# A change to a kernel

A Trainium2 kernel in raw Bass. Each change is traced through the code before it is run; then its result is given, and at the end why.

## The inputs

From the reference program:

~~~python
D_MODEL = 1024
BATCH = 1
SEQ = 256
DEPTH = 1
GRID_W = 64
CTX_LEN = 256
CHUNK = 64
GLA_HEADS = 4
GLA_DK = 64
GLA_DV = 128
GLA_GATE_RANK = 16
GLA_GATE_TAU = 16.0
RET_HEADS = 4
RET_DK = 128
RET_DV = 128
RET_GAMMA_EXP0 = 5
ROPE_BASE = 10000.0
N_EXPERTS = 16
EC_CAPACITY_FACTOR = 2
EXPERT_FF = 1408
N_ADA = 6
EPS = 1e-6
GLA_QK = GLA_HEADS * GLA_DK
GLA_V = GLA_HEADS * GLA_DV
RET_QK = RET_HEADS * RET_DK
RET_V = RET_HEADS * RET_DV
MIX_WIDTH = GLA_V + RET_V
IN_WIDTHS = (GLA_QK, GLA_QK, GLA_V, 2 * GLA_GATE_RANK, GLA_V, RET_QK, RET_QK, RET_V, RET_V)
IN_WIDTH = sum(IN_WIDTHS)
IN_SPLIT_POINTS = tuple(int(p) for p in np.cumsum(IN_WIDTHS)[:-1])
F32 = jnp.float32
DEPTH_2 = 2
D_MIX = D_MODEL
N_MIXERS = 4
GROUP_W = D_MIX // N_MIXERS
N_PARTS = 10
D_IN = N_PARTS * GROUP_W
CONV_A_K = 31
DIFF_HEADS = 4
DIFF_DQK = GROUP_W // (2 * DIFF_HEADS)
DIFF_DV = 2 * DIFF_DQK
ROPE_HALF = DIFF_DQK // 2
Q_BLOCK = 128
CHUNK_2 = 128
SG_GROUPS = 4
CONV_D_K = 3
def setup_inputs(seed=0):
    out = dict(first_inputs(seed))
    for name, value in second_inputs(seed + 1).items():
        if name != "x":
            out[name + "_2"] = value
    return out
def setup_inputs(seed=0):
    import zlib
    import numpy as np
    out = dict(_drawn_inputs(seed))
    spreads = {}
    factors = {'norm1_w': 4.676,
     'gla_gate_b': 5.121,
     'gla_norm_w': 8.0,
     'ret_norm_w': 7.799,
     'norm2_w': 5.976,
     'conv_a_b_2': 8.0,
     'ln_a_g_2': 7.263,
     'ln_a_b_2': 64.0,
     'lam_q1_2': 4.025,
     'lam_k1_2': 5.82,
     'lam_q2_2': 8.0,
     'lam_k2_2': 8.0,
     'subln_g_2': 7.027,
     'sg_ln_g_2': 7.622,
     'sg_ln_b_2': 64.0,
     'sg_b_2': 7.55,
     'norm2_g_2': 3.54}
    for name, (base, spread) in spreads.items():
        noise = np.random.default_rng([zlib.crc32(name.encode()), seed]).standard_normal(out[name].shape)
        drawn = base * np.exp(spread * noise) if base else spread * noise
        out[name] = jnp.asarray(drawn.astype(out[name].dtype))
    for name, factor in factors.items():
        out[name] = (out[name] * factor).astype(out[name].dtype)
    return out
~~~

## The kernel

This version passes the check below. Parts that the changes do not touch are left out, as marked.

~~~python
from contextlib import ExitStack
import numpy as np
import concourse.bass as bass
from concourse import mybir
F32 = mybir.dt.float32
F32R = mybir.dt.float32r
ACT = mybir.ActivationFunctionType
ALU = mybir.AluOpType
AX = mybir.AxisListType
P = 128
T = 256
N2 = 2 * T
D = 1024
KT = D // P
# ... lines 15 to 25 left out
DQ = 32
# ... lines 27 to 97 left out
def build(nc, ap, out):
    with ExitStack() as ctx:
        TOTAL = 53003
        big = ctx.enter_context(nc.sbuf_tensor("big", [P, TOTAL], F32))
        PB = [ctx.enter_context(nc.psum_tensor(f"bank{i}", [P, 512], F32))[:, :] for i in range(8)]
        BIG_AT = nc.sbuf_base - 4 * TOTAL
        sems = {}
        def S(name):
            if name not in sems:
                sems[name] = ctx.enter_context(nc.semaphore(name))
            return sems[name]
        names2, pers = offsets([("resid", KT * N2), ("h", KT * N2), ("c0", C0_N), ("cR", C1_N), ("v0", V0_N),
                                ("wr", KT * E), ("csil", 2 * KT * 32), ("modv", 3 * 96), ("asc", 6 * 16),
                                ("rs", N2), ("rm", 16)])
# ... lines 112 to 135 left out
        rs = pers_view("rs", N2)
        rm = pers_view("rm", 16)
        w_sq, eps_t = rm[:, 0:8], rm[:, 8:9]
# ... lines 139 to 195 left out
        MSLOT = 3 * D
# ... lines 197 to 200 left out
        B3R, b3r_end = offsets([
            ("htm", 2 * D), ("sel", 2 * E * CAP), ("aff", 32), ("sm", 8), ("m8", 8), ("mk", 32), ("pos", 32)], b3_end)
# ... lines 203 to 243 left out
        BC, bc_end = offsets([
            ("qf", 512), ("uf", 512), ("sv", 512), ("bg", 512), ("tg", 512), ("tc", 512), ("glu", 2 * (T + 30)),
            ("cx", 2 * (T + 2)), ("E", 1024), ("WT", T), ("s4", 64), ("rs", 768)], b3_end)
# ... lines 247 to 253 left out
        c_E, c_WT, c_s4, c_rs = cc("E", 2, 2, T), cc("WT", T), cc("s4", 64), cc("rs", 3, T)
# ... lines 255 to 260 left out
        C_TILES = [("A", "gate", 0), ("A", "gate", 1), ("D", "val", 0), ("D", "val", 1), ("A", "q", 0), ("A", "q", 1),
                   ("A", "k", 0), ("A", "k", 1), ("A", "v", 0), ("A", "cg", 0), ("A", "cg", 1), ("D", "xin", 0),
                   ("D", "xin", 1), ("A", "u", 0), ("A", "u", 1), ("A", "sv", 0), ("A", "bg", 0), ("A", "bg", 1)]
# ... lines 264 to 293 left out
        htm_hi = parts32r("htm_hi", B3R["htm"][0], 2, D)
# ... lines 295 to 329 left out
        def w_unit(n):
# ... lines 331 to 333 left out
            return slot(MLP_SLOT[2 + c], 4, D)[:, :, q * 256:(q + 1) * 256]
# ... lines 335 to 362 left out
                ins.then_inc(S(name), 1)
                eng.wait_ge(S(name), n[0])
            return link
        def bc(a, axis, shape):
            return a.unsqueeze(axis).to_broadcast(shape)
        def proj1_pairs():
            s = float(P) ** -0.5
            def fm(dst, m, func=None):
                return (P, T, None, m % 2 * P, "A", dst[:, m, :], func)
            def tm(dst, p):
                return [(P, 512, 2 * x, 0, "D", dst[:, 2 * x:2 * x + 2, p * 256:(p + 1) * 256], None)
                        for x in range(2)]
            out = [[fm(gq, m, 0.125) for m in range(2)],
                   tm(gktm, 0) + [fm(gk, m) for m in range(2)]]
            out += [tm(gv, p) for p in range(2)]
            out += [[(P, 512, 2, 0, "A", rktm[:, 0:2, p * 256:(p + 1) * 256], s)]
                    + [fm(rk, 2 * p + m, s) for m in range(2)] for p in range(2)]
            out += [tm(rv, p) for p in range(2)]
            for dst, func in ((rq, None), (sgg, "silu"), (srg, "silu")):
                out += [[fm(dst, 2 * p + m, func) for m in range(2)] for p in range(2)]
            return out
        def proj1_tiles():
            pairs = proj1_pairs()
            return [[(None,) * 5 + (t[4],) for t in pairs[2 * g] + pairs[2 * g + 1]] for g in range(7)]
        PROJ1_END = [int(x) for x in np.cumsum([len(g) + (n == 1) for n, g in enumerate(proj1_tiles())])]
        PAIR_END = [int(x) for x in np.cumsum([len(g) + (n == 2) for n, g in enumerate(proj1_pairs())])]
        class Tiles:
            def __init__(self):
                self.owner = []
            def add(self, owner):
                self.owner.append(owner)
                return len(self.owner) - 1
            def emptied(self, n):
                o = self.owner[n]
                return S("tile_out_" + o), sum(1 for x in self.owner[:n + 1] if x == o)
        NORMS = [(0, 0, N2), (1, 1, T), (None, 2, T), (2, 3, T), (3, 5, T), (4, 4, T), (5, 6, T), (None, 7, T)]
        SPLIT_NORM = {0: 0, 3: 1, 4: 2, 5: 3, 6: 4}
        H_SPLIT_AT = {0: 0, 3: KT, 4: 3 * KT, 5: 4 * KT, 6: 6 * KT}
        def proj2_tiles(layer):
            nf, nk = T, (T, N2)[layer]
            def fm(col, m, owner, dst, func, n=nf):
                return (P, n, False, col + m * P, None, owner, dst, func)
            out = [[fm(256, m, "A", tg[:, m, 0:nf], "sigmoid") for m in range(2)]
                   + [fm(0, m, "D", glu[:, m, 0:nf // T, 15:15 + T], ("times", tg[:, m, 0:nf], m)) for m in range(2)],
                   [fm(0, m, "A", tc[:, m, 0:nf], None) for m in range(2)]
                   + [fm(256, m, "D", cx[:, m, 0:nf // T, 1:1 + T], ("times", tc[:, m, 0:nf], m)) for m in range(2)],
                   [fm(0, m, "A", qf[:, m, 0:nf], None) for m in range(2)]
                   + [fm(256, m, "A", kf[:, m, 0:nk], None, nk) for m in range(2)],
                   [(P, nk, True, 0, None, "A", vt[:, m * nk // T:(m + 1) * nk // T, :], None) for m in range(2)]
                   + [fm(256, m, "A", uf[:, m, 0:nf], "gelu") for m in range(2)],
                   [(P, nf, True, 0, None, "A", sv[:, m * nf // T:(m + 1) * nf // T, :], "gelu") for m in range(2)]
                   + [fm(256, m, "A", bgf[:, m, 0:nf], None) for m in range(2)]]
            return out
# ... lines 416 to 422 stand in the diff
            at += sum(len(g) for g in proj2_tiles(l_))
            OUT2_AT.append(at)
            at += KT
        def attn_units(layer):
            return [(0, qt, hh) for qt in range(2) for hh in range(4)]
        UNIT_AT = [8, 16]
        ADA_AT_UNIT = [[14], [15], [16], [17, 18], [19], [20], [21, 22], [23]]
        ADA2_BUF = [n % 3 if n < 12 else n % 2 for n in range(24)]
        def ada2_round(n):
            return ADA2_BUF[:n].count(ADA2_BUF[n])
        def n_a(groups):
            return sum(t[5] == "A" for g in groups for t in g)
        def n_d(groups):
            return sum(t[5] == "D" for g in groups for t in g)
        D_TILES_AFTER_OUT = [n_d(proj1_tiles()) + 1 + KT + sum(n_d(proj2_tiles(x)) + KT for x in range(l_ + 1))
                             for l_ in range(2)]
        A_TILES_BEFORE = [n_a(proj1_tiles()), n_a(proj1_tiles()) + n_a(proj2_tiles(0))]
        ADA = [(0, j, b, n % 3) for n, (j, b) in enumerate(((0, "slot1"), (2, "slot2"), (1, "early0"), (3, "early1")))]
        ADA += [(n // 8, 4 + n if n < 8 else n - 8, f"slot{(1, 0, 2)[n % 3]}", (4 + n) % 3) for n in range(14)]
        ADA += [(1, 6 + n, ("late0", "late1")[n % 2], n % 2) for n in range(6)]
        ADA_FIRST, ADA_LATE = 4, 18
        W_OUT1_SLOT = (2, 1)
        def ada_buffer(b):
            return {"early0": slot(3, KT, 512), "early1": slot(4, KT, 512), "late0": ada_ring, "late1": ada_tail,
                    "slot0": slot(0, KT, 512), "slot1": slot(1, KT, 512), "slot2": slot(2, KT, 512)}[b]
        def ada_before(i):
            same = [x for x in range(i) if ADA[x][3] == ADA[i][3]]
            return same[-1] + 1 if same else 0
        def credit(eng, names):
            for name in names:
                eng.sem_inc(S(name), 1)
        block = ctx.enter_context(nc.Block())
        @block.sync
        def _(sp):
            used = [0] * NSLOT
            freed = [None] * NSLOT
            def load(s, dst, src, freed_by):
                for sem, count in freed[s] if isinstance(freed[s], list) else [freed[s]] if freed[s] else []:
                    sp.wait_ge(sem, count)
                sp.dma_start(dst, src).then_inc(S(f"slot_full{s}"), 16)
                used[s] += 1
                freed[s] = freed_by
            sp.dma_start(big[:, PERS + names2["c0"][0]:PERS + names2["c0"][0] + C0_N], ap["c0"]).then_inc(S("first_in"), 16)
            sp.dma_start(big[:, PERS + names2["v0"][0]:PERS + names2["v0"][0] + V0_N], ap["v0"]).then_inc(S("first_in"), 16)
            sp.dma_start(resid[:, :, 0:T], ap["xT"]).then_inc(S("tokens_in"), 16)
            sp.dma_start(resid[:, :, T:N2], ap["ctxT"]).then_inc(S("tokens_in"), 16)
            def ada_load(i, freed_by=None):
                l_, j, b, _ = ADA[i]
                src = ap["w_ada"][j] if l_ == 0 else ap["ada_w_2"][l_ - 1, j]
                if b.startswith("slot"):
                    load(int(b[4]), ada_buffer(b), src, (S("ada_ps"), i + 1))
                else:
                    sp.dma_start(ada_buffer(b), src).then_inc(S("full_" + b), 16)
# ... lines 476 to 497 left out
            for n in range(12 * E):
# ... lines 499 to 503 left out
                else:
                    a, b = DOWN_T[q - 8]
                    dst, src = moe_slot(n % 6, b - a, D), wd[i][:, a:b, :]
# ... lines 507 to 518 left out
            for layer in range(2):
# ... lines 520 to 526 left out
                def mlp_load(i, x):
                    s, c = MLP_SLOT[x], x % 2
                    dst, src = (slot(s, KT, 512), w1[2 * i + c]) if x < 2 else (slot(s, 4, D), w2[2 * i + c])
# ... lines 530 to 561 left out
        def _(pool):
# ... lines 563 to 595 left out
            for layer in range(2):
                for n, j in enumerate(POOL_UNITS):
# ... lines 598 to 600 left out
                    if j == 19 and layer == 0:
# ... lines 602 to 607 left out
                        G.tensor_tensor(resid[:, :, 0:T], resid[:, :, 0:T], bc(rs[:, T:N2], 1, [P, KT, T]), ALU.mult) \
                            .then_inc(S("x_in2"), 1)
        @block.tensor
        def _(pe):
# ... lines 612 to 654 left out
            def norm_sums(k, n):
# ... lines 656 to 664 left out
                m.then_inc(S("ss"), 1)
# ... lines 666 to 692 left out
            for p, pair in enumerate(proj1_pairs()):
# ... lines 694 to 710 left out
                if p == 1:
                    q = tiles.add("D")
# ... lines 713 to 737 left out
            for x in ("A", "D"):
# ... lines 739 to 874 left out
            for n, s in enumerate(W_OUT1_SLOT):
                take(s)
                for m_ in range(4):
                    project((P, T, False, m_ * P, None, "D", None, None), slot(s, KT, 512), mixb1, 4)
# ... lines 879 to 882 left out
            pe.wait_ge(S("tile_out_D"), tiles.owner.count("D"))
# ... lines 884 to 940 left out
            def expert_step(i, q):
# ... lines 942 to 955 left out
                else:
                    a, b = DOWN_T[q - 8]
                    for t in range(a, b):
                        for g in range(4):
                            m = mm(PB[6][32 * g:32 * g + 32, 0:256], hx[:, t, :],
                                   moe_slot(n % 6, b - a, D)[:, t - a, g * 256:(g + 1) * 256], t == 0, t == FT - 1)
# ... lines 962 to 974 left out
            def c_norm_sum():
                for k in range(KT):
                    m = mm(PB[3][:, 0:T], ones, c_mix[:, k, :], k == 0, k == KT - 1)
                m.then_inc(S("ss"), 1)
# ... lines 979 to 1119 left out
            for layer in range(2):
# ... lines 1121 to 1207 left out
                for x in ("A", "D"):
# ... lines 1209 to 1219 left out
                        m = mm(PB[2 * (u % 2) + comp], qf[r, hh // 2, qt * P:(qt + 1) * P], kf[r, hh // 2, :])
                    m.then_inc(S("asc_ps"), 1)
                def weigh_values(u):
                    s_, qt, hh = units[u]
                    pe.wait_ge(S("wt_ready"), u0 + u + 1)
                    for kt in range(4):
                        m = mm(PB[6][(hh % 2) * 64:(hh % 2) * 64 + 64, (hh // 2) * T + qt * P:(hh // 2) * T + (qt + 1) * P],
                               vt[:, kt, hh * 64:(hh + 1) * 64], WT[:, u % 2, kt * P:(kt + 1) * P], kt == 0, kt == 3)
                    m.then_inc(S("pv_ps"), 1)
                scores(0)
                scores(1)
                for u, (s_, qt, hh) in enumerate(units):
                    if u + 2 < len(units):
                        scores(u + 2)
                    if layer == 0:
                        ada_step(ADA_AT_UNIT[u][0])
                    if u in (3, 5):
                        layer_norm_sums(u // 5)
                    if u == 7:
                        pe.wait_ge(S("ln_var"), layer + 2)
                        pe.wait_ge(S("svn_ready"), layer + 2)
                        for g in range(4):
                            for x in range(nf // P):
                                c_ = g // 2 * T + x * P
                                m = mm(PB[5][(g % 2) * 64:(g % 2) * 64 + 64, c_:c_ + P],
                                       sv[:, x, g * 64:(g + 1) * 64], sgw[:, layer, g, :])
                        m.then_inc(S("sg_ps"), 1)
                    pe.wait_ge(S("w_ready"), u0 + u + 1)
                    if u:
                        pe.wait_ge(S("wt_ready"), u0 + u)
                    for kt in range(4):
                        m = mm(PB[4][:, kt * P:(kt + 1) * P], Eb[:, u % 2, 0, kt * P:(kt + 1) * P], dg[:, u % 2, :])
                    m.then_inc(S("wt_ps"), 1)
                    if u:
                        weigh_values(u - 1)
                    if layer == 0 and len(ADA_AT_UNIT[u]) > 1:
                        ada_step(ADA_AT_UNIT[u][1])
                ts = pair_begin(20, "D")
                pe.wait_ge(S("exp_done"), u0 + len(units))
                hb = KT + 24 * layer + KT
                pair_product(20, ts, MIX_ORDER[0], hb, True, False)
                weigh_values(len(units) - 1)
                pair_product(20, ts, MIX_ORDER[1], hb + 1, False, False)
                if layer == 0:
                    ada_cols(23)
                pe.wait_ge(S("osq_ready"), layer + 2)
                mm(PB[4], c2("ones64", P), tc).then_inc(S("oss_ps"), 1)
                for x in range(2, KT):
                    pair_product(20, ts, MIX_ORDER[x], hb + x, False, x == KT - 1)
                for q in range(2, KT):
                    unit_product(20 + q, nf, False, "D")
                norm_sums(k0 + 1, nf)
                if layer == 0:
# ... lines 1273 to 1279 stand in the diff
                    for c in range(2):
                        for q in range(4):
                            n = 4 * c + q
                            if paired and n == 1:
                                continue
                            pe.wait_ge(S("w_lo_ready"), b + 16 * i + n + 1 + (paired and n == 0))
                            pe.wait_ge(S("h1_relu"), 32 * layer + 8 * i + n + 1 + (paired and n == 0))
                            for k in range(KT):
                                if paired and n == 0:
                                    pe.wait_ge(S("h_split"), hb + k + 1)
                                for x in range(2 if paired and n == 0 else 1):
                                    m = split_product(PB[q + x][:, 0:nf], w_parts(n + x, k),
                                                      (h_hi[k][:, 0:nf], h_lo[k][:, 0:nf]), k == 0, k == KT - 1)
                                    if k == KT - 1:
                                        m.then_inc(S(f"h1_ps{c}"), 1)
                    if layer == 0 and paired:
                        pe.wait_ge(S("mod_out"), 7)
                        pe.wait_ge(S("cx_std"), 1)
                    for c in range(2):
                        pe.wait_ge(S("h1_ready"), 32 * layer + 8 * i + 4 * c + 4)
                        for dt in range(KT):
                            n = 8 + 4 * c + dt // 2
                            if dt % 2 == 0:
                                pe.wait_ge(S("w_lo_ready"), b + 16 * i + n + 1)
                            pe.wait_ge(S("y_out"), 64 * layer + 16 * i + 8 * c + dt + 1)
                            for q in range(4):
                                m = split_product(PB[4 + dt % 4][:, 0:nf], w_parts(n, q, 4, dt % 2),
                                                  (h1_hi[c][:, q, 0:nf], h1_lo[c][:, q, 0:nf]), q == 0, q == 3)
                            m.then_inc(S(f"y_ps{c}"), 1)
                mlp_pe(0, True)
                with pe.Fori(1, 4) as i:
                    mlp_pe(i, False)
                if layer:
                    norm_sums(7, T)
        NORM_SETS = [(0, 0, 8), (0, 1, 32), (1, 3, 8), (1, 5, 32), (2, 4, 8), (2, 6, 32)]
        U_AT = {(0, 0): (5, 0), (2, 0): (5, 256), (2, 1): (6, 0), (1, 0): (7, 0), (1, 1): (7, 256), (3, 1): (4, 0)}
        @block.scalar
        def _(act):
            link = linker(act, "act_chain")
            A = nc.scalar.activation
            act.sem_inc(S("h1_relu"), 4)
            def ada_out(*chunks):
                for i in chunks:
                    c = ADA[i][3]
                    act.wait_ge(S("ada_ps"), i + 1)
                    if ada_before(i):
                        act.wait_ge(S("ada_cols"), ada_before(i))
                    A(part[:, c, :], PB[c], ACT.Copy).then_inc(S("ada_part"), 1)
            def norm_sqrt(k, n):
                A(rm[:, 9:10], eps_t, ACT.Sqrt)
                act.wait_ge(S("ss"), SS_AT[k] + 1)
                A(rs[:, 0:n], PB[SS_BANK[k]][:, 0:n], ACT.Sqrt, bias=eps_t, scale=1.0 / D).then_inc(S("rms"), 1)
            def norm_shift(k):
                a = NORMS[k][0]
                layer, _, row = NORM_SETS[a]
                for t in range(KT):
                    act.wait_ge(S("hn"), t + 1)
                    A(h[:, t, 0:T], h[:, t, 0:T], ACT.Identity, bias=modv[:, layer, row - 8 + t, 0:1]).then_inc(S("h_a"), 1)
            act.wait_ge(S("first_in"), 32)
            act.wait_ge(S("csil_zero"), 1)
            for b in range(2):
                A(csil[:, b, :, 0:2], v0("cv", 2, 2, KT)[:, b, :, :].rearrange("p s k -> p k s"), ACT.Silu) \
                    .then_inc(S("silu_c"), 1)
            A(lg[:, 1, :], v0("rdl", 8), ACT.Abs).then_inc(S("log_steps"), 1)
            def norm_high(k, first=0, last=KT):
                a, _, n = NORMS[k]
                layer, _, row = NORM_SETS[a]
                for t in range(first, last):
                    act.wait_ge(S("h_scaled"), KT * SPLIT_NORM[k] + t + 1)
                    for s_ in range(n // T):
                        c_ = slice(s_ * T, (s_ + 1) * T)
                        i_ = A((h_hi if k else hh1)[t][:, c_], h[:, t, c_], ACT.Identity, bias=modv[:, layer, row - 8 + t, s_:s_ + 1])
                    i_.then_inc(S("h_hi_ready"), 1)
            act.wait_ge(S("tokens_in"), 32)
# ... lines 1354 to 1373 left out
            for p, pair in enumerate(proj1_pairs()):
# ... lines 1375 to 1380 left out
                for M, N, tt, _, owner, dst, func in pair:
                    if owner == "A":
# ... lines 1383 to 1388 left out
                        else:
                            i_ = A(dst, src, ACT.Copy, scale=func or 1.0)
# ... lines 1391 to 1397 left out
                if p == 6:
                    link(A(lt, lt, ACT.Exp, scale=-1.0))
                    act.wait_ge(S("log_steps"), 1)
                    link(A(lg[:, 1, :], lg[:, 1, :], ACT.Exp, scale=-1.0))
                if p == 7:
                    A(lt, lt, ACT.Ln, bias=1.0).then_inc(S("log_steps"), 1)
                    A(lg[:, 1, :], lg[:, 1, :], ACT.Ln, bias=1.0).then_inc(S("log_steps"), 1)
            act.wait_ge(S("tile_in"), PROJ1_END[-1])
            for n in range(4):
                act.wait_ge(S("decay_ps"), n + 1)
                dst = kw[:, n, :] if n < 2 else ke[:, n - 2, :]
                A(dst, PB[4 + n], ACT.Exp, scale=1 / GATE_TAU).then_inc(S("decay_out"), 1)
            ada_out(4, 5)
            for d in range(2):
                act.wait_ge(S("decay_ps"), d + 5)
                i_ = A(EA[:, d, :], PB[4 + d], ACT.Exp, scale=1 / GATE_TAU)
            i_.then_inc(S("decay_out"), 1)
            act.wait_ge(S("gla_step"), 4)
            link(A(ep, em, ACT.Exp, scale=1 / GATE_TAU))
            A(em, em, ACT.Exp, scale=-1 / GATE_TAU).then_inc(S("decay_out"), 1)
# ... lines 1418 to 1431 left out
            def decays(hh):
# ... lines 1433 to 1436 left out
                for d in range(2):
                    i_ = A(dec[:, b, d * 512:(d + 1) * 512], c1("rel", 2, 512)[:, d, :], ACT.Exp,
                           scale=lg[:, 0, d * 4 + hh:d * 4 + hh + 1])
                i_.then_inc(S("dec_in"), 1)
                for d in range(2):
                    i_ = A(rqd[:, b, d * T:(d + 1) * T], c1("qpos", 2, T)[:, d, :], ACT.Exp,
                           scale=lg[:, 0, d * 4 + hh:d * 4 + hh + 1])
# ... lines 1444 to 1452 left out
            A(rs[:, 0:16], rs[:, 0:16], ACT.Sqrt).then_inc(S("hn_rms"), 1)
# ... lines 1454 to 1504 left out
            def c_exps(u):
                act.wait_ge(S("amax"), u + 1)
                for comp in range(2):
                    c_ = 2 * (u % 2) + comp
                    i_ = A(c_E[:, u % 2, comp, :], PB[comp][:, 0:T], ACT.Exp, bias=c_s4[:, 16 + c_:17 + c_],
                           scale=float(DQ) ** -0.5, accum_out=c_s4[:, 20 + c_:21 + c_])
# ... lines 1511 to 1516 left out
            def ctx_step(step):
                for x, base in enumerate((C_SQ1, C_SQ2)):
# ... lines 1519 to 1524 left out
                    if step == base + 2:
                        act.wait_ge(S("ss"), x + 3)
                        A(c_rs[:, 0, :], PB[3][:, 0:T], ACT.Sqrt, bias=eps_t, scale=1.0 / D).then_inc(S("rms"), 1)
                    if step in (base + 3, base + 4):
                        for t in range(4 * (step - base - 3), 4 * (step - base - 2)):
                            act.wait_ge(S("c_hs"), KT * x + t + 1)
                            A(c_h[:, t, :], c_h[:, t, :], ACT.Identity,
                              bias=modv[:, 1, 24 * x + t, 1:2]).then_inc(S("c_h"), 1)
# ... lines 1533 to 1544 left out
                if step == C_LN - 2:
                    act.wait_ge(S("sv_var"), 1)
                    A(c_s4[:, 12:14], c_s4[:, 12:14], ACT.Sqrt).then_inc(S("sv_std"), 1)
                if step == C_LN + 1:
                    act.wait_ge(S("ln_var"), 1)
                    A(c_rs, c_rs, ACT.Sqrt).then_inc(S("ln_std"), 1)
                if step == C_LN + 2:
                    act.wait_ge(S("ln_out"), 1)
                    for m_ in range(2):
                        i_ = A(c_mix[:, m_, :], c_tg[:, m_, :], ACT.Silu, bias=v2(0, "lab", 2)[:, m_:m_ + 1],
                               scale=v2(0, "lag", 2)[:, m_:m_ + 1])
# ... lines 1556 to 1569 left out
            for half in range(2):
                act.wait_ge(S("acc_done"), 2 * E - 1 + half)
                for t in range(4 * half, 4 * half + 4):
                    A(h[:, t, 0:T], resid[:, t, 0:T], ACT.Square).then_inc(S("sq_a"), 1)
                    if half == 0:
                        A(h[:, t, T:N2], resid[:, t, 0:T], ACT.Square, scale=v0("norms", 8, KT)[:, 2, t:t + 1]) \
                            .then_inc(S("sq_a"), 1)
            FUNC = {None: ACT.Copy, "silu": ACT.Silu, "gelu": ACT.Gelu_apprx_tanh, "sigmoid": ACT.Sigmoid}
            for layer in range(2):
# ... lines 1579 to 1599 left out
                if layer == 0:
                    A(rm[:, 9:10], eps_t, ACT.Sqrt)
                    act.wait_ge(S("rr_var"), 1)
                    A(rs[:, 0:T], rs[:, 0:T], ACT.Sqrt).then_inc(S("rms"), 1)
                    ada2_out(0)
                    A(rs[:, T:N2], PB[4][:, 0:T], ACT.Sqrt, bias=eps_t, scale=1.0 / D).then_inc(S("r1_std"), 1)
# ... lines 1606 to 1610 left out
                for group in proj2_tiles(layer):
                    for M, N, tok_major, _, _, owner, dst, func in group:
                        j = n - PROJ2_AT[layer]
                        if owner == "A":
# ... lines 1615 to 1618 left out
                            scale = float(DQ) ** -0.5 if j in (8, 9) else 1.0
                            total = s4[:, 8 + j - 16:9 + j - 16] if j in (16, 17) else None
                            A(dst, src, FUNC[func], scale=scale, accum_out=total).then_inc(S("tile_out_A"), 1)
# ... lines 1622 to 1626 left out
                link(A(s4[:, 10:12], s4[:, 8:10], ACT.Copy, scale=-1.0 / GW))
                for m_ in range(2):
                    i_ = A(sv_dev[:, m_, :], sv[:, m_, :], ACT.Square, bias=s4[:, 10 + m_:11 + m_],
                           accum_out=s4[:, 12 + m_:13 + m_])
                link(i_)
                A(s4[:, 12:14], s4[:, 12:14], ACT.Sqrt, bias=eps_t, scale=1.0 / GW).then_inc(S("sv_std"), 1)
                if layer == 0:
                    ada2_out(12)
                    ada2_out(13)
                act.wait_ge(S("lam_in"), layer + 2)
                A(s4[:, 2:4], s4[:, 0:2], ACT.Exp).then_inc(S("lam_exp"), 1)
                units = attn_units(layer)
                u0 = UNIT_AT[layer]
                def exps(u):
                    act.wait_ge(S("amax"), u0 + u + 1)
                    if u >= 2:
                        act.wait_ge(S("wt_ps"), u0 + u - 1)
                    for comp in range(2):
                        i_ = A(Eb[:, u % 2, comp, :], PB[2 * (u % 2) + comp], ACT.Exp,
                               bias=s4[:, 16 + 2 * (u % 2) + comp:17 + 2 * (u % 2) + comp],
                               accum_out=s4[:, 20 + 2 * (u % 2) + comp:21 + 2 * (u % 2) + comp])
                    i_.then_inc(S("exp_done"), 1)
                exps(0)
                for u, (s_, qt, hh) in enumerate(units):
                    if u + 1 < len(units):
                        exps(u + 1)
                    if layer == 0:
                        ada2_out(ADA_AT_UNIT[u][0])
                    if u == 7:
                        act.wait_ge(S("ln_var"), layer + 2)
                        A(rs[:, 0:nf], rs[:, 0:nf], ACT.Sqrt).then_inc(S("ln_std"), 1)
                    act.wait_ge(S("wt_ps"), u0 + u + 1)
                    if u >= 2:
                        act.wait_ge(S("pv_ps"), u0 + u - 1)
                    A(WT[:, u % 2, :], PB[4], ACT.Copy).then_inc(S("wt_ready"), 1)
                    if layer == 0 and len(ADA_AT_UNIT[u]) > 1:
                        ada2_out(ADA_AT_UNIT[u][1])
                    if u == 5:
                        act.wait_ge(S("yd_ready"), layer + 1)
                        h_high(MIX_ORDER[:2])
                act.wait_ge(S("pv_ps"), u0 + len(units))
                A(tc, PB[6][:, :].rearrange("p (a b) -> p a b", a=2), ACT.Square).then_inc(S("osq_ready"), 1)
                act.wait_ge(S("yc_ready"), layer + 1)
                h_high(MIX_ORDER[2:4])
                act.wait_ge(S("oss_ps"), layer + 2)
                A(rs, PB[4], ACT.Sqrt, bias=eps_t, scale=1.0 / 64).then_inc(S("o_rms"), 1)
                act.wait_ge(S("ln_out"), layer + 2)
                for m_ in range(2):
                    i_ = A(mix[:, m_, 0:nf], acca[:, m_, 0:nf], ACT.Silu,
                           bias=v2(layer, "lab", 2)[:, m_:m_ + 1], scale=v2(layer, "lag", 2)[:, m_:m_ + 1])
                i_.then_inc(S("ya_ready"), 1)
                act.wait_ge(S("ya_ready"), layer + 1)
                h_high(MIX_ORDER[4:6])
                act.wait_ge(S("mix2_ready"), layer + 1)
                h_high(MIX_ORDER[6:])
                for q in range(KT):
                    w_high(20 + q + NWB)
                    act.wait_ge(S("tile_out_D"), D_TILES_AFTER_OUT[layer] - KT + q + 1)
                    A(sq_out[:, q, 0:nf], resid[:, q, 0:nf], ACT.Square).then_inc(S("sq_a"), 1)
                    if layer == 0:
# ... lines 1687 to 1693 stand in the diff
                    for n in range(16):
                        c, q = n // 4, n % 4
                        act.wait_ge(*unit_done(layer, i, n))
                        if n < 8:
                            act.wait_ge(S(f"y_ps{c}"), 32 * layer + 8 * i + 9)
                            A(h1[:, c, q, 0:nf], PB[q][:, 0:nf], ACT.Relu).then_inc(S("h1_relu"), 1)
                        if n < 12 or not last:
                            m, r = (n + NWB) % 16, i + (n >= 12)
                            if m % 4 == 0:
                                s = MLP_SEM[m // 4]
                                act.wait_ge(S(f"slot_full{s}"), 16 * (mlp_loads[layer][s] + 1) + r * 16)
                            A(round_split(w_hi, m), w_unit(m), ACT.Copy).then_inc(S("w_hi_ready"), 1)
                        if n < 8 and last and layer == 0:
                            act.wait_ge(S("cx_scaled"), n + 1)
                            A(h_hi[n][:, T:N2], h[:, n, T:N2], ACT.Identity, bias=modv[:, 2, n, 1:2]).then_inc(S("cx_hi"), 1)
                        if n >= 12 and last:
                            nx = T
                            for dt in (2 * q, 2 * q + 1):
                                act.wait_ge(S("y_out"), 64 * layer + 56 + dt + 1 + 4)
                                A(h[:, dt, 0:nx], resid[:, dt, 0:nx], ACT.Square).then_inc(S("sq_a"), 1)
                        if n < 8:
                            act.wait_ge(S("h1_sq"), 32 * layer + 8 * i + n + 1)
                            A(h1_hi[c][:, q, 0:nf], h1[:, c, q, 0:nf], ACT.Copy).then_inc(S("h1_hi_ready"), 1)
                with act.Fori(0, 3) as i:
                    mlp_round(i, False)
                mlp_round(3, True)
                act.wait_ge(S("y_out"), 64 * (layer + 1) + 4)
            norm_sqrt(7, T)
        @block.vector
        def _(dve):
            link = linker(dve, "dve_chain")
            V = nc.vector
            dve.sem_inc(S("w_lo_ready"), LEAD)
            dve.sem_inc(S("y_out"), 4)
            def tt(o, a, b, op):
                return V.tensor_tensor(o, a, b, op)
            def norm_apply(k, n, first=0, last_=KT):
                rstd = rs
                a, w, _ = NORMS[k]
                if a is None:
                    for t in range(KT):
                        V.scalar_tensor_tensor(resid[:, t, 0:n], resid[:, t, 0:n],
                                               v0("norms", 8, KT)[:, w, t:t + 1], rstd[:, 0:n], ALU.mult, ALU.mult) \
                            .then_inc(S("final"), 1)
                    return None
                layer, _, row = NORM_SETS[a]
                if k not in SPLIT_NORM:
                    for t in range(KT):
                        i_ = V.scalar_tensor_tensor(h[:, t, 0:T], resid[:, t, 0:T], asc[:, a, t, 0:1], rstd[:, 0:T],
                                                    ALU.mult, ALU.mult)
                        i_.then_inc(S("hn"), 1)
                    return i_
                hh = h_hi if k else hh1
                for t in range(first, last_ + 1):
# ... lines 1748 to 1761 left out
            def norm_rest(k, n):
                dve.wait_ge(S("rms"), SS_AT[k] + 1)
                link(V.reciprocal(rs[:, 0:n], rs[:, 0:n]))
# ... lines 1765 to 1768 left out
            V.memset(eps_t, EPS).then_inc(S("eps_set"), 1)
# ... lines 1770 to 1797 left out
            dve.wait_ge(S("rms"), 1)
            link(V.reciprocal(rs, rs))
# ... lines 1800 to 1806 left out
            for p, pair in enumerate(proj1_pairs()):
                for M, N, tt_, _, owner, dst, func in pair:
                    if owner == "D":
# ... lines 1810 to 1926 left out
            V.tensor_scalar(rs[:, 0:16], PB[4][:, 0:32].rearrange("p (t x) -> p t x", x=2)[:, :, 0], 1.0 / P, EPS,
                            ALU.mult, ALU.add).then_inc(S("hn_step"), 1)
            dve.wait_ge(S("hn_rms"), 1)
            link(V.reciprocal(rs[:, 0:16], rs[:, 0:16]))
            tt(view(B1["la"][0], 16, P), bc(ident, 1, [P, 16, P]), bc(rs[:, 0:16], 2, [P, 16, P]), ALU.mult) \
# ... lines 1932 to 2007 left out
            def c_taps(src, acc, w, x, bias):
                for m_ in range(2):
# ... lines 2010 to 2013 left out
                    elif bias is not None:
                        i_ = V.tensor_scalar(acc[:, m_, :], win, sc, bias[:, m_:m_ + 1], ALU.mult, ALU.add)
# ... lines 2016 to 2035 left out
            def c_norm_step(x, at):
# ... lines 2037 to 2043 left out
                if at == 2:
                    dve.wait_ge(S("rms"), x + 3)
# ... lines 2046 to 2126 left out
            def ctx_step(step):
# ... lines 2128 to 2140 left out
                if n is not None and C_TILES[n][0] == "D":
# ... lines 2142 to 2181 left out
            for layer in range(2):
# ... lines 2183 to 2197 left out
                if layer == 0:
                    dve.wait_ge(S("ss"), SS_AT[3] + 1)
                    link(V.tensor_scalar(rs[:, T:N2], PB[4][:, 0:T], EPS / D, EPS * EPS, ALU.mult, ALU.add))
                    V.scalar_tensor_tensor(rs[:, 0:T], PB[4][:, T:N2], 1.0 / D, rs[:, T:N2], ALU.mult, ALU.add) \
# ... lines 2202 to 2204 left out
                    V.reciprocal(rs[:, T:N2], rs[:, T:N2]).then_inc(S("r1_ready"), 1)
# ... lines 2206 to 2219 left out
                def taps(src, acc, w, first, last, bias):
                    for x in range(first, last):
                        for m in range(2):
# ... lines 2223 to 2226 left out
                            elif bias is not None:
                                i_ = V.tensor_scalar(acc[:, m, :], win, sc, bias[:, m:m + 1], ALU.mult, ALU.add)
# ... lines 2229 to 2234 left out
                for g, group in enumerate(proj2_tiles(layer)[:2]):
                    for x, (M, N, _, _, _, owner, dst, func) in enumerate(group):
                        if owner == "D":
# ... lines 2238 to 2287 left out
                def mixer_step(u):
# ... lines 2289 to 2317 left out
                        dve.wait_ge(S("taps"), TAPS_AT[0])
                        tt(mix[:, 6:8, 0:nf], accd[:, :, 0:nf], bgf[:, :, 0:nf], ALU.mult).then_inc(S("yd_ready"), 1)
                    if u == 5:
                        dve.wait_ge(S("ln_ps"), 2 * layer + 4)
                        V.tensor_scalar(rs[:, 0:nf], PB[5][:, 0:nf], 1.0 / GW, EPS, ALU.mult, ALU.add) \
                            .then_inc(S("ln_var"), 1)
                    if u == 6:
                        h_low(0)
                        h_low(1)
                maxima(0)
                for u, (s_, qt, hh) in enumerate(units):
                    if u + 1 < len(units):
                        maxima(u + 1)
                    c_, r_ = 20 + 2 * (u % 2), 58 + 2 * (u % 2)
                    dve.wait_ge(S("exp_done"), u0 + u + 1)
                    link(V.reciprocal(s4[:, r_:r_ + 2], s4[:, c_:c_ + 2]))
                    link(V.scalar_tensor_tensor(s4[:, r_ + 1:r_ + 2], s4[:, r_ + 1:r_ + 2], s4[:, 4:5], s4[:, c_:c_ + 1],
                                                ALU.mult, ALU.mult))
                    V.tensor_scalar(dg[:, u % 2, :], ident, s4[:, r_:r_ + 1], None, ALU.mult)
                    e1, e2 = Eb[:, u % 2, 0, :], Eb[:, u % 2, 1, :]
                    V.scalar_tensor_tensor(e1, e2, s4[:, r_ + 1:r_ + 2], e1, ALU.mult, ALU.add).then_inc(S("w_ready"), 1)
                    mixer_step(u)
                dve.wait_ge(S("ln_std"), layer + 2)
                link(V.reciprocal(rs[:, 0:nf], rs[:, 0:nf]))
                tt(acca[:, :, 0:nf], acca[:, :, 0:nf], bc(rs[:, 0:nf], 1, [P, 2, nf]), ALU.mult) \
                    .then_inc(S("ln_out"), 1)
                dve.wait_ge(S("sg_ps"), layer + 2)
                for gt in range(2):
                    m4 = mix[:, 4 + gt, 0:nf].rearrange("p (a b) -> p a b", b=P)
                    i_ = tt(m4, PB[5][:, gt * T:(gt + 1) * T].rearrange("p (a b) -> p a b", b=P),
                            bc(v2(layer, "sgb", 2, P)[:, gt, :], 1, [P, nt, P]), ALU.add)
                link(i_)
                tt(mix[:, 4:6, 0:nf], mix[:, 4:6, 0:nf], uf[:, :, 0:nf], ALU.mult).then_inc(S("yc_ready"), 1)
                h_low(2)
                h_low(3)
                dve.wait_ge(S("o_rms"), layer + 1)
                link(V.reciprocal(rs, rs))
                for m_ in range(2):
                    i_ = V.scalar_tensor_tensor(mix[:, 2 + m_, 0:nf], PB[6][:, m_ * T:(m_ + 1) * T], s4[:, 62:63],
                                                rs[:, m_ * T:(m_ + 1) * T], ALU.mult, ALU.mult)
                i_.then_inc(S("mix2_ready"), 1)
                for x in range(4, KT):
                    h_low(x)
                n = OUT2_AT[layer]
                def add_residual(dt, bank, row):
                    return V.scalar_tensor_tensor(resid[:, dt, 0:T], bank[:, 0:T], modv[:, 1 + layer, row + dt, 0:1],
                                                  resid[:, dt, 0:T], ALU.mult, ALU.add)
                if layer == 0:
                    dve.wait_ge(S("x_in2"), 1)
                for dt in range(KT):
                    dve.wait_ge(S("tile_in"), n + dt + 1)
                    add_residual(dt, PB[(n + dt) % 4], 16).then_inc(S("tile_out_D"), 1)
                    d_out[0] += 1
                    w_low(20 + dt + NWB)
                dve.wait_ge(S("tile_out_D"), d_out[0])
                norm_rest(k0 + 1, nf)
                if layer == 0:
                    dve.wait_ge(S("cx_std"), 1)
                    V.reciprocal(rs[:, T:N2], rs[:, T:N2])
                    dve.wait_ge(S("ada2_cols"), 24)
                    tt(modv[:, 2, :, :], PB[7][:, 256:352].rearrange("p (a b) -> p a b", b=2),
                       bc(v0("bada", 3, 48)[:, 2, :], 2, [P, 48, 2]), ALU.add).then_inc(S("mod_out"), 1)
                    dve.wait_ge(S("mod_out"), 7)
                    scales(4, 5)
                def take_unit(i, n):
                    c, q = n // 4 % 2, n % 4
                    if n < 8:
                        dve.wait_ge(S("h1_relu"), 32 * layer + 8 * i + n + 1 + 4)
                        tt(h1[:, c, q, 0:nf], h1[:, c, q, 0:nf], h1[:, c, q, 0:nf], ALU.mult) \
                            .then_inc(S("h1_sq"), 1)
                        return
                    for dt in (2 * q, 2 * q + 1):
                        dve.wait_ge(S(f"y_ps{c}"), 32 * layer + 8 * i + dt + 1 + 9)
                        dve.wait_ge(S("y_out"), 64 * layer + 16 * i + 8 * c + dt + 1)
                        add_residual(dt, PB[4 + dt % 4], 40).then_inc(S("y_out"), 1)
                def h1_low(i, n):
                    c, q = n // 4, n % 4
                    dve.wait_ge(S("h1_hi_ready"), 32 * layer + 8 * i + n + 1)
                    tt(h1_lo[c][:, q, 0:nf], h1[:, c, q, 0:nf], h1_hi[c][:, q, 0:nf].bitcast(F32), ALU.subtract) \
                        .then_inc(S("h1_ready"), 1)
                def context_low(k):
                    dve.wait_ge(S("cx_hi"), k + 1)
                    V.scalar_tensor_tensor(h_lo[k][:, T:N2], h[:, k, T:N2], modv[:, 2, k, 1:2],
                                           h_hi[k][:, T:N2].bitcast(F32), ALU.add, ALU.subtract).then_inc(S("cx_split"), 1)
                def mlp_round(i, last):
                    for n in range(16):
                        if last and layer == 0 and n < 9:
                            if n:
                                context_low(n - 1)
                            if n < 8:
                                V.scalar_tensor_tensor(h[:, n, T:N2], resid[:, n, T:N2], asc[:, 4, n, 1:2], rs[:, T:N2],
                                                       ALU.mult, ALU.mult).then_inc(S("cx_scaled"), 1)
                        take_unit(i, n)
                        if n < 12 or not last:
                            m = (n + NWB) % 16
                            dve.wait_ge(S("w_hi_ready"), split_no(layer, 28) + 16 * i + n + NWB + 1)
                            tt(round_split(w_lo, m), w_unit(m), round_split(w_hi, m).bitcast(F32), ALU.subtract) \
                                .then_inc(S("w_lo_ready"), 1)
                        if n < 8:
                            h1_low(i, n)
                with dve.Fori(0, 3) as i:
                    mlp_round(i, False)
                mlp_round(3, True)
                dve.wait_ge(S("y_out"), 64 * (layer + 1) + 4)
            norm_rest(7, T)
    return
def pack_inputs(inputs):
    I = {k: np.asarray(v) for k, v in inputs.items()}
    def fm(a):
        return np.ascontiguousarray(a.T.reshape(-1, P, a.shape[0]).transpose(1, 0, 2))
    def vec(a):
        return a.reshape(-1, P).T
    def rows(a):
        return np.broadcast_to(a.reshape(1, -1), (P, a.size))
# ... lines 2432 to 2462 left out
    ada, halves, ffs = range(0, 6 * D, 512), range(0, D, 512), range(0, D_FF, 512)
# ... lines 2464 to 2481 left out
    arr["u_out_2"] = columns(I["w_out_2"][0], range(0, D, P), P)
# ... lines 2483 to 2485 left out
    arr["ada_half"] = blocks(I["ada_w_2"][1], range(0, 6 * D, 256), 256)
    arr["mlp_w2_2"] = np.ascontiguousarray(I["mlp_w2_2"].reshape(2, 8, 4, P, D).transpose(0, 1, 3, 2, 4))
    return arr
def kernel(**inputs):
# ... lines 2490 to 2499 left out
    return np.ascontiguousarray(got.transpose(2, 1, 0).reshape(1, T, D))
~~~

## The check

Each version is built for the chip and then run in the instruction-level simulator with its race detector on. The run must end, and the outputs must be finite and agree with the reference within bounds. A version can fail by a data race, a semaphore race, a deadlock, NaN or inf, wrong values, a read of memory that it has not written, or a refusal by the build. The simulator fills memory that was never written with NaN and refuses most reads of bytes that still belong to an earlier tile. The race detector takes semaphore waits and drains, with what follows from them, as order. Queue order serves between TensorE's matmuls and transposes, except in the row-tile case below; on another engine it does not order a compute instruction's write after an earlier compute instruction's read, whatever the distance. It also counts as data races, when nothing orders them, two engines on one PSUM bank and 32-partition quadrant, reads included; two matmuls from different row tiles of one tiling mode into one bank and quadrant; and two Pool instructions in which different Q7 cores both read or both write the same 16 partitions, the cores being counted from each operand's start partition. A wait on an engine's compute instruction covers its earlier compute instructions. Most reads of SBUF or PSUM bytes last written under another tensor's name are refused, padding included.

## Change 1, to the kernel above

~~~diff
--- before.py
+++ after.py
@@ -416,7 +416,7 @@
         sq_out, ROLLED = view(B4["E"][0], KT, T), {1: "h", 4: "out", 5: "h", 6: "out", 7: "h"}
         SQ_AT = {0: 0, 1: 4, 3: 12, 4: 24, 5: 32, 6: 40, 7: 48}
         SS_BANK = {0: 4, 1: 2, 3: 4, 4: 4, 5: 0, 6: 4, 7: 0}
-        SS_AT = {0: 0, 1: 1, 3: 4, 4: 5, 5: 6, 6: 7, 7: 8}
+        SS_AT = {0: 0, 1: 1, 3: 4, 4: 5, 5: 7, 6: 8, 7: 9}
         PROJ2_AT, OUT2_AT, at = [], [], PROJ1_END[-1] + KT
         for l_ in range(2):
             PROJ2_AT.append(at)
@@ -1273,7 +1273,7 @@
                     for k in range(KT):
                         pe.wait_ge(S("cx_sq"), k + 1)
                         m = mm(PB[5][:, 0:T], ones, h[:, k, T:N2], k == 0, k == KT - 1)
-                    m.then_inc(S("cx_ss"), 1)
+                    m.then_inc(S("ss"), 1)
                 b = dve_split(layer, 28)
                 hb = KT + 24 * layer + 2 * KT
                 def mlp_pe(i, paired):
@@ -1687,7 +1687,7 @@
                         A(h[:, q, T:N2], resid[:, q, T:N2], ACT.Square).then_inc(S("cx_sq"), 1)
                 norm_sqrt(k0 + 1, nf)
                 if layer == 0:
-                    act.wait_ge(S("cx_ss"), 1)
+                    act.wait_ge(S("ss"), 7)
                     A(rs[:, T:N2], PB[5][:, 0:T], ACT.Sqrt, bias=eps_t, scale=1.0 / D).then_inc(S("cx_std"), 1)
                 norm_high(k0 + 1)
                 def mlp_round(i, last):
~~~

### Trace

1. Hunk 1 moves `SS_AT` for k = 5, 6, 7 from 6, 7, 8 to 7, 8, 9; no buffer moves. Hunk 2 (TensorE) makes the layer 0 context sum of squares in `PB[5][:, 0:T]` increment `ss` instead of `cx_ss`. Hunk 3 (ScalarE) replaces `act.wait_ge(S("cx_ss"), 1)` by `act.wait_ge(S("ss"), 7)` ahead of the square root that reads `PB[5]` into `rs[:, T:N2]`.

2. Hunk 2, count on `ss`. Increments in TensorE program order are norm 0 -> 1, norm 1 -> 2, and two `c_norm_sum` calls -> 3 and 4. These agree with `act.wait_ge(S("ss"), x + 3)`. Norm 3 gives 5, agreeing with `SS_AT[3] + 1` = 5 on VectorE. `norm_sums(k0 + 1, nf)` in layer 0 is norm 4 and gives 6. The moved increment gives 7. Layer 1 gives norm 5 -> 8 and norm 6 -> 9; `norm_sums(7, T)` -> 10. The new table plus one reads 8, 9, 10 for these, so the `ss` side agrees.

3. Hunk 3: can `ss` reach 7 before the context product ends? All seven increments are printed on TensorE instructions, and the seventh sits on the last matmul of the `PB[5]` group. The Trainium skill's TensorE page states that matmuls start and complete in program order, so 7 means that the group is complete. `norm_sqrt(4, nf)` waits `ss >= 6`, which the norm 4 sum alone meets in `SS_BANK[4]` = 4. The context group that runs on is in bank 5, so the two do not meet in one bank. Closed by the wait for 7 and the separate banks.

4. Is a semaphore race introduced on `ss`? Its printed increments come from one engine in order, and every wait names a distinct total. Nothing printed lets a different increment meet a wait. The moved increment is issued after `m.then_inc(S("ss"), 1)` of `norm_sums`, so 6 and 7 cannot be exchanged.

5. Hunk 1, other readers of `SS_AT`. The table serves a second semaphore: `norm_rest` has `dve.wait_ge(S("rms"), SS_AT[k] + 1)` followed by `link(V.reciprocal(rs[:, 0:n], rs[:, 0:n]))`. Does `rms` also gain one increment in layer 0?

6. Count on `rms`. `norm_sqrt` gives one per call: norm 0 -> 1 (matched by `dve.wait_ge(S("rms"), 1)`), and norm 1 -> 2. The context square root `A(c_rs[:, 0, :], ...)` gives 3 and 4, matched by `dve.wait_ge(S("rms"), x + 3)`. Norm 3's `A(rs[:, 0:T], rs[:, 0:T], ACT.Sqrt).then_inc(S("rms"), 1)` gives 5. `norm_sqrt(4)` gives 6, and the layer 0 wait is `SS_AT[4] + 1` = 6, which is met. The context square root after it keeps `.then_inc(S("cx_std"), 1)`, so `rms` stays at 6.

7. Layer 1: the square root for norm 5 makes `rms` 7, while `norm_rest(5, ...)` would now wait for 8. The call for norm 5 itself lies in left-out lines, but the printed `norm_rest(k0 + 1, nf)` is norm 6 in layer 1. It waits for `SS_AT[6] + 1` = 9, while norm 6's square root makes only 8. The printed tail `norm_rest(7, T)` waits for 10, while `norm_sqrt(7, T)` makes 9.

8. Could a later increment fill the gap? For norm 6, the next `rms` increment is `norm_sqrt(7, T)`. It stands after `act.wait_ge(S("y_out"), 64 * (layer + 1) + 4)`, and `y_out` comes from VectorE's `add_residual` in `mlp_round`, behind the blocked `norm_rest`. For norm 7 nothing follows on ScalarE. Could left-out lines add an `rms` increment? The old table had `rms` waits of 7, 8, 9 at these places with the same producers, and this change adds no producer, so each wait now asks for one more than the value its own producer brings.

9. Other consequences: `cx_ss` no longer appears on any printed line; a wait on it in left-out lines cannot be seen, and none is needed. `scales(4, 5)` and the context split still wait on `cx_std` and `mod_out`, which have their increments. Operands and memory are unaltered by the diff.

10. Weighing: the `ss` bookkeeping is consistent, and the new wait orders the `PB[5]` read. The shared table raises the `rms` waits of norms 5, 6 and 7 with no matching increment. On every schedule VectorE stops in layer 1, first at norm 5's wait for 8 if it uses `norm_rest`, otherwise at norm 6. ScalarE and TensorE then stop behind it. The forecast is a hang.

Verdict before the run: it deadlocks (chance of passing: 3 in 100).

### Result

The version deadlocked.

~~~text
DeadlockException: Deadlock detected!
simulate(): machine quiescent with 74 timeline(s) still parked — deadlock:
  core 0 I-11591: parked on SemWait { wait: SyncWait { sync_type: semaphore, id: 223, ant_name: Some("h_scaled"), wait_mode: sem_ge_imm, wait_value: Some(25), wait_reg: None }, receive_overhead_ns: 8 }
  core 0 I-14077: parked on SemWait { wait: SyncWait { sync_type: semaphore, id: 222, ant_name: Some("rms"), wait_mode: sem_ge_imm, wait_value: Some(8), wait_reg: None }, receive_overhead_ns: 7 }
[cut]
~~~

## Trying a fix

Step 7 found it. The parked wait `rms` >= 8 is norm 5's `SS_AT[5] + 1`, likely through `norm_rest`, while its square root makes 7; the `h_scaled` wait for 25 (`KT * 3 + 1`) follows. The repair restores 7, 8 and 9 in `norm_rest`, which serves norms 6 and 7 too.

~~~diff
--- before.py
+++ after.py
@@ -1761,5 +1761,5 @@
                         i_.then_inc(S("h_split"), 1)
             def norm_rest(k, n):
-                dve.wait_ge(S("rms"), SS_AT[k] + 1)
+                dve.wait_ge(S("rms"), SS_AT[k] + (k < 5))
                 link(V.reciprocal(rs[:, 0:n], rs[:, 0:n]))
                 return norm_apply(k, n)
~~~

`norm_rest` now waits for 6 at norm 4 and for 7, 8 and 9 at norms 5, 6 and 7, which are the totals their own square roots bring. The `ss` waits keep 8, 9 and 10, so the moved context increment stays. No increment or operand changes. The remaining risk is a left-out `rms` wait that reads `SS_AT` outside `norm_rest`, or a fault in layer 1 that the hang hid; neither looks likely. Chance of passing: 93 in 100.

The patched version passed the check.

The run confirms that the program ends and passes; it was not run on a chip. The patch cures the fault: each of the norm 5, 6 and 7 waits again asks for its own root's total. It keeps the whole change and adds no order. It gives up only the plain shared table; a separate `rms` table would also serve. That norm 5 uses `norm_rest` was a guess at left-out lines, marked likely, and the pass fits it.

## Why change 1 failed

One table with one offset may serve two semaphores only while both gain increments at the same places; the patch gives `rms` an offset of its own from k = 5 on. Before the change they did: the context sum counted on `cx_ss` and its square root on `cx_std`, so both stayed outside the numbering of `ss` and `rms`. The rule comes from the code: a wait needs increments that add up to its value. The Trainium skill's page on hangs names unsatisfiable semaphore waits as a cause, so a chip would hang too (not run).

The trace in hindsight. Step 7 decided it. Step 3 is false in "All seven increments are printed": the three incrementing lines are printed, but the calls that run them are printed for only two of the seven, `norm_sums(k0 + 1, nf)` for norm 4 and the context sum. The counts for norms 0, 1 and 3 and for both `c_norm_sum` runs rested on left-out lines, checked against printed waits. Step 8 tested norms 6 and 7 but not whether norm 6's increment could release norm 5; the message shows ScalarE parked before it. The result settles the doubt of step 10: the stop is at norm 5. The patched version passed with the waits of norms 5, 6 and 7 lowered by one in `norm_rest` alone, which bears out the count.

To carry over. When a change renumbers a table of semaphore counts, list every semaphore whose waits read that table and recount the increments of each, not just of the one that gained an increment.
